# A change to a kernel

A Trainium2 kernel in raw Bass. Each change is traced through the code before it is run; then its result is given, and at the end why.

## The inputs

From the reference program:

~~~python
D_MODEL = 1024
BATCH = 1
SEQ = 512
DEPTH = 2
HEAD_DIM = 64
SWA_Q_HEADS = 8
SWA_KV_HEADS = 2
SWA_GROUP = SWA_Q_HEADS // SWA_KV_HEADS
SWA_WINDOW = 128
MOBA_HEADS = 8
MOBA_BLOCK = 256
MOBA_TOPK = 3
MOBA_Q_CHUNK = 128
HGRN_HEADS = 8
HGRN_DK = D_MODEL // HGRN_HEADS
HGRN_DV = D_MODEL // HGRN_HEADS
HGRN_WIDTH = HGRN_HEADS * HGRN_DK
HGRN_CHUNK = 64
D_FF = 2816
N_EVEN = (DEPTH + 1) // 2
N_ODD = DEPTH // 2
DEEPNORM_ALPHA = (2 * DEPTH) ** 0.25
DEEPNORM_BETA = (8 * DEPTH) ** -0.25
FFN_RES_WEIGHT = 0.5
LN_EPS = 1e-5
RMS_EPS = 1e-6
ATTN_SCALE = HEAD_DIM ** -0.5
SWA_Q_W = SWA_Q_HEADS * HEAD_DIM
SWA_KV_W = SWA_KV_HEADS * HEAD_DIM
MOBA_W = MOBA_HEADS * HEAD_DIM
EVEN_SPLITS = (SWA_Q_W, SWA_Q_W + SWA_KV_W, SWA_Q_W + 2 * SWA_KV_W,
               SWA_Q_W + 2 * SWA_KV_W + MOBA_W, SWA_Q_W + 2 * SWA_KV_W + 2 * MOBA_W)
EVEN_IN_WIDTH = SWA_Q_W + 2 * SWA_KV_W + 3 * MOBA_W
EVEN_OUT_WIDTH = SWA_Q_W + MOBA_W
_drawn_inputs = setup_inputs
def setup_inputs(seed: int = 0) -> dict:
    key = jax.random.key(seed)
    ks = jax.random.split(key, 13)
    f32 = jnp.float32
    def nrm(k, shape, scale):
        return jax.random.normal(k, shape, f32) * scale
    return {
        "x": nrm(ks[0], (BATCH, SEQ, D_MODEL), 1.0),
        "ffn_w1": nrm(ks[1], (DEPTH, 2, D_MODEL, D_FF), D_MODEL ** -0.5),
        "ffn_w3": nrm(ks[2], (DEPTH, 2, D_MODEL, D_FF), D_MODEL ** -0.5),
        "ffn_w2": nrm(ks[3], (DEPTH, 2, D_FF, D_MODEL), D_FF ** -0.5 * DEEPNORM_BETA),
        "ln_g": 1.0 + nrm(ks[4], (DEPTH, 3, D_MODEL), 0.02),
        "ln_b": nrm(ks[5], (DEPTH, 3, D_MODEL), 0.02),
        "attn_w_in": nrm(ks[6], (N_EVEN, D_MODEL, EVEN_IN_WIDTH), D_MODEL ** -0.5),
        "attn_sinks": nrm(ks[7], (N_EVEN, SWA_Q_HEADS), 1.0),
        "attn_w_out": nrm(ks[8], (N_EVEN, EVEN_OUT_WIDTH, D_MODEL), EVEN_OUT_WIDTH ** -0.5 * DEEPNORM_BETA),
        "hgrn_w_in": nrm(ks[9], (N_ODD, D_MODEL, 4 * HGRN_WIDTH), D_MODEL ** -0.5),
        "hgrn_norm_g": 1.0 + nrm(ks[10], (N_ODD, HGRN_DV), 0.02),
        "hgrn_w_out": nrm(ks[11], (N_ODD, HGRN_WIDTH, D_MODEL), HGRN_WIDTH ** -0.5 * DEEPNORM_BETA),
        "hgrn_lower_bounds": nrm(ks[12], (DEPTH, HGRN_WIDTH), 0.1),
    }
def setup_inputs(seed=0):
    import zlib
    import numpy as np
    out = dict(_drawn_inputs(seed))
    spreads = {}
    factors = {'attn_sinks': 8.0, 'hgrn_norm_g': 23.349, 'hgrn_lower_bounds': 8.0}
    for name, (base, spread) in spreads.items():
        noise = np.random.default_rng([zlib.crc32(name.encode()), seed]).standard_normal(out[name].shape)
        drawn = base * np.exp(spread * noise) if base else spread * noise
        out[name] = __import__('jax').numpy.asarray(drawn.astype(out[name].dtype))
    for name, factor in factors.items():
        out[name] = (out[name] * factor).astype(out[name].dtype)
    return out
~~~

## The kernel

This version passes the check below. Parts that the changes do not touch are left out, as marked.

~~~python
import numpy as np
import concourse.bass as bass
from concourse import mybir
from contextlib import ExitStack
F32 = mybir.dt.float32
F32R = mybir.dt.float32r
ALU = mybir.AluOpType
ACT = mybir.ActivationFunctionType
AX = mybir.AxisListType
P = 128
D = 1024
T = 512
DFF = 2816
NT = T // P
DC = D // P
GW = 256
NG = DFF // GW
SLAB = 2048
RING = 3
HALF = D // 2
# ... lines 21 to 27 left out
HALF_CHUNK = 64
FREE_AT_START = 4
HD = 64
# ... lines 31 to 34 left out
PHASES = [("ffn", (0, 0), (0, 0), 0.5), ("attn", 0, (0, 1), 1.0), ("ffn", (0, 1), (0, 2), 0.5),
          ("ffn", (1, 0), (1, 0), 0.5), ("hgrn", 0, (1, 1), 1.0), ("ffn", (1, 1), (1, 2), 0.5)]
# ... lines 37 to 39 left out
SIZES = {"ffn": (FFN_RING, 2, 3), "attn": (13, 4, 4), "hgrn": (20, 4, 4)}
PRODUCTS = ["P1", "P2", "P6", "P5", "P7", "P3", "P4"]
# ... lines 42 to 44 left out
RIGHT_USER = {RIGHT[name]: name for name in RIGHT}
RIGHT_HALF = {RIGHT[name]: i % 2 for i, name in enumerate(PRODUCTS)}
# ... lines 47 to 51 left out
ADDED = {"P1": 0, "P2": 2, "P6": 4, "P5": 6, "P7": 10, "P3": 14, "P4": 16}
N_ADDED = 18
def layout(phases):
    out, s, k, h = [], 0, 0, 0
    for ph in phases:
        out.append((s, k, h))
# ... lines 58 to 71 stand in the diff
def mixer_slabs(kind):
    first, between = MIXER_SLABS[kind]
    return first + [x for names in between for x in names] + [("down", 3)]
def mixer_blocks(kind):
    return 2 * sum(name != "down" for name, _ in mixer_slabs(kind))
def blocks_until(kind, name, group):
    slabs = mixer_slabs(kind)
    return 2 * sum(x[0] != "down" for x in slabs[:slabs.index((name, group)) + 1])
def held_quarter(kind, step):
    return step[0] == "quarter" and step[2] == 3 and step[1] == len(mixer_slabs(kind)) - 2
def mixer_schedule(kind):
    quarters = iter([("quarter", s, c) for s in range(2, len(mixer_slabs(kind)) - 1) for c in range(4)])
# ... lines 84 to 86 left out
    if kind == "attn":
        for u in range(3):
            steps += [("scores", u)] + ([("norm_probs", u - 1)] if u else []) + fill(1)
        for u in range(UNITS[4]):
            steps.append(("turn_probs", u))
            if u + 3 < UNITS[4]:
                steps.append(("scores", u + 3))
            if u + 2 < UNITS[4]:
                steps.append(("norm_probs", u + 2))
            steps += fill(FILLS[u][0])
            steps += [("values", u)] + fill(FILLS[u][1])
        return steps + fill(2)
    for g in range(4):
        own = [("level", g, a) for a in range(0 if g == 0 else 2, 8)] + [("turn_keys", g), ("updates", g)]
        n = 4 * len(MIXER_SLABS[kind][1][g]) - 4
        for at, step in enumerate(own):
            steps += [step] + fill(n * (at + 1) // len(own) - n * at // len(own))
        steps.append(("outputs", g))
        if g < 3:
            steps.append(("level", g + 1, 0))
        steps += fill(1) + [("norm", g)] + fill(1)
        if g < 3:
# ... lines 109 to 120 stand in the diff
def attention_unit(u):
    if u < UNITS[2]:
        return u // 2, SWA_UNITS[u % 2], u % 2, u % 2 == 1
    v = u - UNITS[2]
    return 4 + v // 3, MOBA_UNITS[v % 3], v % 3, v % 3 == 2
def unit_blocks(u):
# ... lines 127 to 129 left out
def build_trunk(nc, x_in, w1, w3, w2, ln_g, ln_b, aw_in, sinks, aw_out, hw_in, hnorm, hw_out, lbs_in, out,
                phases=None):
    phases = PHASES if phases is None else phases
# ... lines 133 to 135 left out
    slot_of, spare_slot, free = {}, {}, [0, 1, 2]
    for n, ph in enumerate(phases):
        s0 = bases[n][0]
        if ph[0] == "ffn":
            spare_slot[n] = free[2]
            for i in range(FFN_RING):
                slot_of[s0 + i] = free[i] if i < RING else free[1 - i % 2] if i < UPS else free[(i + 1 - UPS) % RING - 2]
# ... lines 143 to 147 left out
    before = [[p[0] for p in phases[:n] if p[0] != "ffn"] for n in range(len(phases))]
    block_base = [sum(mixer_blocks(kind) for kind in kinds) for kinds in before]
    out_base = [8 * kinds.count("hgrn") for kinds in before]
    with ExitStack() as ctx:
# ... lines 152 to 155 left out
        raw = sb("raw", [P, RING, SLAB])
        w_hi = sb("w_hi", [P, RING, SLAB], F32R)
        w_lo = sb("w_lo", [P, RING, SLAB], F32R)
        x = sb("x", [P, NT, D])
        xt_hi = sb("xt_hi", [P, DC, T], F32R)
        xt_lo = sb("xt_lo", [P, DC, T], F32R)
# ... lines 162 to 218 left out
        values = cut(2, NT, GW)
        out_gate = cut(2, NT, GW)
# ... lines 221 to 257 left out
        raw_landed = [sem(f"raw_landed{i}") for i in range(RING)]
        hi_ready = sem("hi_ready")
        lo_ready = sem("lo_ready")
# ... lines 261 to 296 left out
        proj_done = sem("proj_done")
        proj_kept = sem("proj_kept")
# ... lines 299 to 337 left out
        raw_free, w_free, raw_loads = {}, {}, {}
        last_raw, last_w, n_loads = {}, {}, [0] * RING
        for n, ph in enumerate(phases):
            s0, f = bases[n][0], ffn_index[n]
            names = mixer_slabs(ph[0]) if ph[0] != "ffn" else [None] * FFN_RING
            blocks, downs = block_base[n], bases[n][1]
            for i, name in enumerate(names):
                s, slot = s0 + i, slot_of[s0 + i]
                if name is None and i == UPS:
# ... lines 347 to 353 stand in the diff
                    g = min(i // 2, NG - 1)
                    last_w[slot] = (up3_done if i % 2 or i > UPS else up1_done, 2 * (NG * f + g) + 2)
                elif name is None and i == UPS + 2:
                    last_w[slot] = first_down_of_two, f + 1
                    downs += 1
                elif name is None or name[0] == "down":
                    last_w[slot] = y_done, 8 * (downs + 1) + 4 * (name == ("down", 2))
# ... lines 361 to 367 stand in the diff
                return [part[:].rearrange("p j t -> p (j t)")[:, k * T:(k + 1) * T].rearrange("p (j t) -> p j t", j=2)
                        for part in (h_hi, h_lo)]
            return a_hi[:, k - 2], a_lo[:, k - 2]
        def left_source(name):
            first, second = slice(0, T // 2), slice(T // 2, T)
            return {"A11": hid[:, :, first], "A21": hid[:, :, second], "A12": hid_odd[:, :, first],
                    "A22": hid_odd[:, :, second], "S1": left_sum1[:], "S2": hid[:, :, first],
                    "S3": hid[:, :, second], "S4": hid_odd[:, :, first]}[name]
        def right_parts(n, name):
            cols = slice(RIGHT_HALF[name] * SLAB // 2, (RIGHT_HALF[name] + 1) * SLAB // 2)
            return [part[:, spare_slot[n], cols].rearrange("p (c n) -> p c n", c=2) for part in (w_hi, w_lo)]
        def right_source(n, name):
# ... lines 380 to 382 left out
            slab = raw_odd[:] if slab else raw[:, spare_slot[n]]
            return slab.rearrange("p (c n) -> p c n", c=2)[:, :, half * HALF:(half + 1) * HALF]
        def right_free(f, p, name):
            at = PRODUCTS.index(RIGHT_USER[name])
            if at >= 2:
                return product_done, product_count(f, p, PRODUCTS[at - 2])
            if p:
                return product_done, product_count(f, p - 1, ("P4", "P3")[at])
# ... lines 391 to 393 left out
            return 2 * s + j if s < 2 else j
        block = ctx.enter_context(nc.Block())
        @block.sync
        def _(sp):
            def load_slab(s, src):
                if raw_free[s]:
# ... lines 400 to 405 stand in the diff
                else:
                    sp.wait_ge(lo_ready, bases[n][0] + 3)
                sp.dma_start(raw[:, spare_slot[n], :].rearrange("p (c n) -> p c n", n=D), src).then_inc(even_landed, 16)
            def load_odd(n, f, p, src):
                if p:
                    sp.wait_ge(right_lo_ready, right_count(f, p - 1, "T4"))
                elif n:
                    sp.wait_ge(ln_done, NT * n)
                sp.dma_start(raw_odd[:].rearrange("p (c n) -> p c n", n=D), src).then_inc(odd_landed, 16)
            def load_params(n):
                l, k = phases[n][2]
                if n:
                    sp.wait_ge(ln_done, NT * n)
                sp.dma_start(lng[:], ln_g[l, k:k + 1, :].broadcast_to([P, D])).then_inc(par_loaded[0], 16)
                sp.dma_start(lnb[:], ln_b[l, k:k + 1, :].broadcast_to([P, D])).then_inc(par_loaded[1], 16)
            def up_slab(w, g):
                return w[:, g * GW:(g + 1) * GW].rearrange("(c p) n -> p c n", p=P)
            def down_slab(w, g):
                return w[g * GW:(g + 1) * GW, :].rearrange("(c p) n -> p c n", p=P)
            def load_x(t):
                sp.dma_start(x[:, t, :], x_in[0, t * P:(t + 1) * P, :]).then_inc(x_loaded[t], 16)
            def load_x_half(t, half, landed):
                cols = slice(half * HALF, (half + 1) * HALF)
                sp.dma_start(x[:, t, cols], x_in[0, t * P:(t + 1) * P, cols]).then_inc(landed, 16)
            def load_first_half(half, src, landed):
                dst = raw[:, 0, half * SLAB // 2:(half + 1) * SLAB // 2]
                sp.dma_start(dst.rearrange("p (c n) -> p c n", n=GW),
                             src[:, half * DC // 2:(half + 1) * DC // 2, :]).then_inc(landed, 16)
            def load_small():
                sp.dma_start(sink_b[:], sinks[0:1, :].broadcast_to([P, 8])).then_inc(small_loaded, 16)
                sp.dma_start(norm_col[:], hnorm.rearrange("o p -> p o")).then_inc(small_loaded, 16)
                sp.dma_start(lb_rows[:], lbs_in.rearrange("l (h k) -> (l h) k", k=P)).then_inc(small_loaded, 16)
            for t in range(2):
                load_x_half(t, 0, x_half_loaded[t])
            for n, (kind, wi, _, _) in enumerate(phases):
# ... lines 441 to 471 left out
                            load_slab(s0 + 4 * p + 9, up_slab(b, 2 * p + 4))
                            load_odd(n, fi, p + 1, down_slab(c, 2 * p + 3))
                    for i, src in enumerate((down_slab(c, NG - 3), up_slab(b, NG - 1), down_slab(c, NG - 2),
                                             down_slab(c, NG - 1))):
                        load_slab(s0 + UPS + i, src)
                else:
# ... lines 478 to 483 stand in the diff
                                   "kb": moba + 512 + (g - 2) * GW, "vb": moba + 1024 + (g - 2) * GW}
                            src = down_slab(aw_out[0], g) if name == "down" else \
                                aw_in[0][:, col[name]:col[name] + GW].rearrange("(c p) n -> p c n", p=P)
                        else:
                            src = down_slab(hw_out[0], g) if name == "down" else \
                                hw_in[0][:, HGRN_PART[name] * D + g * GW:HGRN_PART[name] * D + (g + 1) * GW]\
                                .rearrange("(c p) n -> p c n", p=P)
                        load_slab(s0 + s, src)
            for t in range(NT - 1):
                sp.wait_ge(ln_done, NT * last_phase + t + 1)
                sp.dma_start(out[0, t * P:(t + 1) * P, :], x[:, t, :]).then_inc(out_stored, 16)
            for half in range(2):
                cols = slice(half * HALF, (half + 1) * HALF)
                sp.wait_ge(ln_done, NT * last_phase + NT + half)
                sp.dma_start(out[0, (NT - 1) * P:T, cols], x[:, NT - 1, cols]).then_inc(out_stored, 16)
            sp.wait_ge(out_stored, 16 * (NT + 1))
        @block.gpsimd
        def _(pool):
# ... lines 502 to 521 left out
            def attention_tables():
                for table, tiles in [(dist_swa, SWA_UNITS[0] + SWA_UNITS[1])] + list(zip(dist_moba, MOBA_UNITS)):
                    at = 0
# ... lines 525 to 534 left out
            def low(s):
                pool.wait_ge(hi_ready, s + 1)
                for part in range(4):
                    cols = slice(part * SLAB // 4, (part + 1) * SLAB // 4)
                    op = pool.tensor_tensor(w_lo[:, slot_of[s], cols], raw[:, slot_of[s], cols],
                                            w_hi[:, slot_of[s], cols].bitcast(F32), ALU.subtract)
                op.then_inc(lo_ready, 1)
# ... lines 542 to 551 left out
            pool.wait_ge(lo_ready, 2)
            low(2)
            for n, (kind, _, _, _) in enumerate(phases):
                s0 = bases[n][0]
                if kind == "ffn":
                    for j in range(RING, FFN_RING):
# ... lines 558 to 563 left out
                        norm_powers(n, tiles)
                        if n == last_phase and j == 0:
                            shift(n, tiles)
                else:
                    slabs, plan = mixer_slabs(kind), mixer_schedule(kind)
                    if kind == "attn":
# ... lines 570 to 576 stand in the diff
                            pool.tensor_tensor(rms[:], rms_in[:], neghalf[:], ALU.pow).then_inc(rms_ready, 1)
                        for s in split_at.get(at, ()):
                            if s <= len(slabs) and s0 + s < n_slabs:
                                low(s0 + s)
                    for j, tiles in ((0, (0, 1)), (1, (2, 3)), (2, ())):
                        if j and n < last_phase:
                            pool.wait_ge(ln_done, NT * n + 2 * j)
                            low(s0 + len(slabs) + j)
                        norm_powers(n, tiles)
        @block.scalar
        def _(act):
            def high(s):
                act.wait_ge(raw_landed[slot_of[s]], raw_loads[s])
                if w_free[s]:
                    act.wait_ge(*w_free[s])
                act.activation(w_hi[:, slot_of[s], :], raw[:, slot_of[s], :], ACT.Copy).then_inc(hi_ready, 1)
            def turn_high(turn, t):
                for b in range(2):
                    act.wait_ge(turn_done, 8 * turn + 2 * t + b + 1)
                    act.activation(xt_hi[:, 4 * b:4 * b + 4, t * P:(t + 1) * P],
                                   bank[4 + 2 * (t % 2) + b].rearrange("p (c n) -> p c n", n=P),
                                   ACT.Copy).then_inc(xt_hi_done, 1)
            def gates(G):
                for j in range(2):
# ... lines 601 to 603 left out
                    act.activation(gate[:, j, :], bank[j][:], ACT.Silu).then_inc(gate_done, 1)
            def left_high(f, p, name):
# ... lines 606 to 611 left out
                act.activation(left_parts(name)[0], left_source(name), ACT.Copy).then_inc(left_hi_ready, 1)
            def right_high(n, f, p, name):
# ... lines 614 to 618 left out
                act.activation(right_parts(n, name)[0], right_source(n, name), ACT.Copy).then_inc(right_hi_ready, 1)
            def hid_high(src, G, used, count):
                for j in range(2):
                    act.wait_ge(hid_done, 2 * G + j + 1)
                    act.wait_ge(used, count)
                    act.activation(h_hi[:, j, :], src[:, j, :], ACT.Copy).then_inc(h_hi_done, 1)
# ... lines 625 to 630 left out
            def first_turn_high(b):
                for t in range(2):
                    act.wait_ge(turn_done, 2 * b + t + 1)
                    act.activation(xt_hi[:, 4 * b:4 * b + 4, t * P:(t + 1) * P],
                                   bank[4 + 2 * t + b].rearrange("p (c n) -> p c n", n=P),
                                   ACT.Copy).then_inc(xt_hi_done, 1)
            first_turn_high(0)
            act.wait_ge(raw_half_landed, 16)
            act.activation(w_hi[:, 0, 0:SLAB // 2], raw[:, 0, 0:SLAB // 2], ACT.Copy).then_inc(hi_half_ready, 1)
            first_turn_high(1)
            act.wait_ge(raw_landed[0], 16)
            act.activation(w_hi[:, 0, SLAB // 2:SLAB], raw[:, 0, SLAB // 2:SLAB], ACT.Copy).then_inc(hi_ready, 1)
# ... lines 643 to 647 left out
            act.activation(lb_t[:].rearrange("p l h -> p (l h)"), bank[4][:, 0:16], ACT.Copy).then_inc(lb_exp, 1)
            act.wait_ge(set_up, 2)
            act.activation(lb_e[:], lb_t[:], ACT.Exp).then_inc(lb_exp, 1)
            def keep_block(kind, slabs, s, j, block):
                name, g = slabs[s]
                src = bank[proj_bank(s, j)]
                two_tiles = src.rearrange("p (t n) -> p t n", n=GW)
                act.wait_ge(proj_done, block + 1)
                if name == "q" and kind == "attn":
                    op = act.activation(q_t[:, g % 2, j, :], src, ACT.Copy, scale=SCALE)
                elif name == "kv" and j == 0:
                    act.activation(k_swa[0:HD, 0, :], src[0:HD, :], ACT.Copy).then_inc(kv_halves, 1)
                    op = act.activation(k_swa[HD:P, 1, :], src[HD:P, :], ACT.Copy)
                elif name == "kv":
                    op = act.activation(v_swa, src.rearrange("p (t n) -> p t n", n=P), ACT.Copy)
                elif name == "kb":
                    op = act.activation(k_moba[:, g % 2, j, :], src, ACT.Copy)
                elif name == "vb":
                    op = act.activation(v_moba[g % 2][:, 2 * j:2 * j + 2, :], two_tiles, ACT.Copy)
                elif name == "f":
                    if g:
                        act.wait_ge(keys_ready, 2 * (g - 1) + j + 1)
                    act.activation(sig_pos[:, j, :], src, ACT.Sigmoid)
# ... lines 671 to 680 stand in the diff
                    act.dma_start(k_swa[HD:P, 0, :], k_swa[0:HD, 0, :]).then_inc(kv_copied[0], 16)
                    act.wait_ge(proj_kept, block + 1)
                    act.dma_start(k_swa[0:HD, 1, :], k_swa[HD:P, 1, :]).then_inc(kv_copied[1], 16)
            def exponentials(u):
                pair, tiles, _, _ = attention_unit(u)
                act.wait_ge(neg_max_ready, u + 1)
                at = 0
                for i in range(2):
                    head = 2 * pair + i
                    for n_, (tile, keys) in enumerate(tiles):
                        part = probs[u % 3][:, at:at + len(keys) * P]
# ... lines 692 to 694 left out
                        at += len(keys) * P
# ... lines 696 to 699 left out
            def probs_first_bank(u):
                act.wait_ge(probs_turned, u + 1)
                act.activation(probs_t[:, u % 2, 0:4 * P], bank[4], ACT.Copy).then_inc(probs_t_act, 1)
            def pair_out_high(pair, K0):
                g, j = divmod(pair, 2)
                act.wait_ge(pair_done, pair + 1)
                src, dst = bank[6 + j], (odd_hi if g % 2 else h_hi)[:, j, :]
                if g == 3:
                    src, dst = src.rearrange("p (c n) -> p c n", c=2), last_h(xt_hi, j)
                elif g == 2:
                    act.wait_ge(y_done, 8 * (K0 + 1))
                act.activation(dst, src, ACT.Copy).then_inc(h_hi_done, 1)
            def turned_out_high(outs, K, last):
                if not outs:
                    act.wait_ge(small_loaded, 48)
                for j in range(2):
                    act.wait_ge(out_turned, outs + j + 1)
                    src, dst = bank[4 + j], h_hi[:, j, :]
                    if last:
                        src, dst = src.rearrange("p (c n) -> p c n", c=2), last_h(xt_hi, j)
                    elif K:
                        act.wait_ge(y_done, 8 * K)
                    act.activation(dst, src, ACT.Copy, scale=norm_col[:]).then_inc(h_hi_done, 1)
            for n, (kind, _, _, _) in enumerate(phases):
                s0, K0, H0 = bases[n]
                if kind == "ffn":
# ... lines 726 to 765 left out
                    for j in range(2):
                        act.wait_ge(hid_done, 2 * (G0 + NG))
                        act.activation(last_h(xt_hi, j), hid[:, j, :].rearrange("p (c n) -> p c n", c=2),
                                       ACT.Copy).then_inc(h_hi_done, 1)
                    if n < last_phase:
                        high(s0 + FFN_RING)
                        high(s0 + FFN_RING + 1)
                else:
                    slabs, plan = mixer_slabs(kind), mixer_schedule(kind)
                    block, outs = block_base[n], out_base[n]
                    for s in range(2):
                        for j in range(2):
# ... lines 778 to 784 stand in the diff
                            if name != "down" and step[2] % 2 == 1:
                                keep_block(kind, slabs, step[1], step[2] // 2, block)
                                block += 1
                        elif step[0] == "scores":
                            exponentials(step[1])
                        elif step[0] == "turn_probs":
                            probs_first_bank(step[1])
                        elif step[0] == "values" and attention_unit(step[1])[3]:
                            pair_out_high(attention_unit(step[1])[0], K0)
                        elif step[0] == "turn_keys":
                            for h in range(2):
                                act.wait_ge(keys_turned, 2 * step[1] + h + 1)
                                act.activation(keys_tok[:, h, :], bank[4 + h], ACT.Copy).then_inc(keys_tok_ready, 1)
                        elif step[0] == "outputs":
# ... lines 799 to 803 left out
                        elif step[0] == "turn_out":
# ... lines 805 to 810 left out
            for t in range(2):
                act.wait_ge(centred, NT * last_phase + t + 1)
                act.wait_ge(rstd_ready, NT * last_phase + t + 1)
                act.activation(x[:, t, :], x[:, t, :], ACT.Copy, scale=rstd[:, t:t + 1]).then_inc(scaled, 1)
        @block.vector
        def _(dve):
            def turn_low(turn, t):
                for b in range(2):
                    dve.wait_ge(xt_hi_done, 8 * turn + 2 * t + b + 1)
                    part = (slice(None), slice(4 * b, 4 * b + 4), slice(t * P, (t + 1) * P))
                    dve.tensor_tensor(xt_lo[part], bank[4 + 2 * (t % 2) + b].rearrange("p (c n) -> p c n", n=P),
                                      xt_hi[part].bitcast(F32), ALU.subtract).then_inc(xt_lo_done, 1)
            def hiddens(G):
                dst = (hid, hid_odd)[G % NG % 2]
                for j in range(2):
                    dve.wait_ge(gate_done, 2 * G + j + 1)
                    dve.wait_ge(up3_done, 2 * G + j + 1)
                    dve.tensor_tensor(dst[:, j, :], bank[2 + j][:], gate[:, j, :], ALU.mult).then_inc(hid_done, 1)
# ... lines 829 to 880 left out
            def combine_kept(f):
                def add(dst, src):
                    dve.tensor_tensor(dst, dst, src, ALU.add).then_inc(kept_combined, 1)
# ... lines 884 to 942 left out
            def norm_probs(u):
# ... lines 944 to 953 left out
                at = 0
# ... lines 955 to 967 left out
            def decays_and_keys(g, j, first_block):
                head = 2 * g + j
                dve.wait_ge(proj_kept, first_block + blocks_until("hgrn", "f", g) - 1 + j)
# ... lines 971 to 974 left out
            def level(g, a):
                q_, k_, par = qp[:, g % 2], ks[:, g % 2], g % 2
                dve.wait_ge(level_done, 8 * g + a + 1)
                if a == 0:
                    for i in range(2):
                        rows = slice(i * HALF_CHUNK, (i + 1) * HALF_CHUNK)
# ... lines 981 to 1004 left out
                else:
                    n_ = HALF_CHUNK // (2 * m)
                    for i in range(2):
                        rows = slice(i * HALF_CHUNK, (i + 1) * HALF_CHUNK)
                        dst = within_halves[rows, :, i, :].rearrange("p x (b two e) -> p x b two e", two=2, e=m)[:, :, :, 1, :]
                        own = pair_mask[rows, a - 1, i * HALF_CHUNK // 2:(i + 1) * HALF_CHUNK // 2]
                        op = dve.copy_predicated(dst, own.rearrange("p (b e) -> p b e", e=m)[:, None, :, :]
                                                 .broadcast_to([HALF_CHUNK, 8, n_, m]),
                                                 bank[2 + a % 2][rows, 0:8 * HALF_CHUNK // 2]
# ... lines 1014 to 1027 left out
                    if c < 2:
                        then(op)
                op.then_inc(states_ready, 1)
            def mean_squares(g):
                dve.wait_ge(squares_done, 2 * g + 2)
                then(dve.tensor_reduce(mean_sq[:], squares, AX.X, ALU.add))
# ... lines 1034 to 1040 stand in the diff
                        op = dve.scalar_tensor_tensor(
                            out=normed[:, t, h * P:(h + 1) * P],
                            in0=bank[4 + t // 2][:, (t % 2) * GW + h * P:(t % 2) * GW + (h + 1) * P],
                            scalar=rms[:, 2 * t + h:2 * t + h + 1], in1=out_gate[:, g % 2, t, h * P:(h + 1) * P],
                            op0=ALU.mult, op1=ALU.mult)
                op.then_inc(normed_ready, 1)
            def turned_out_low(g, H0):
                for j in range(2):
                    dve.wait_ge(h_hi_done, 2 * (H0 + g) + j + 1)
                    src, high_, low_ = bank[4 + j], h_hi[:, j, :], h_lo[:, j, :]
                    if g == 3:
                        src, high_, low_ = (src.rearrange("p (c n) -> p c n", c=2), last_h(xt_hi, j), last_h(xt_lo, j))
                    dve.scalar_tensor_tensor(out=low_, in0=src, scalar=norm_col[:], in1=high_.bitcast(F32),
                                             op0=ALU.mult, op1=ALU.subtract).then_inc(h_lo_done, 1)
            def last_down_and_norm(n, K, weight):
# ... lines 1056 to 1082 left out
                def normalise_halves(t):
                    dve.wait_ge(rstd_ready, NT * n + t + 1)
                    for half in range(2):
                        cols = slice(half * HALF, (half + 1) * HALF)
                        dve.scalar_tensor_tensor(out=x[:, t, cols], in0=x[:, t, cols], scalar=rstd[:, t:t + 1],
                                                 in1=lnb[:, cols], op0=ALU.mult, op1=ALU.add).then_inc(ln_done, 1)
# ... lines 1089 to 1121 left out
            def first_low(s):
                dve.wait_ge(hi_ready, s + 1)
                dve.tensor_tensor(w_lo[:, s, :], raw[:, s, :], w_hi[:, s, :].bitcast(F32),
                                  ALU.subtract).then_inc(lo_ready, 1)
            def first_turn_low(b):
                for t in range(2):
                    dve.wait_ge(xt_hi_done, 2 * b + t + 1)
                    part = (slice(None), slice(4 * b, 4 * b + 4), slice(t * P, (t + 1) * P))
                    dve.tensor_tensor(xt_lo[part], bank[4 + 2 * t + b].rearrange("p (c n) -> p c n", n=P),
                                      xt_hi[part].bitcast(F32), ALU.subtract).then_inc(xt_lo_done, 1)
            def first_low_half(half, ready, done):
                dve.wait_ge(ready, 1)
                cols = slice(half * SLAB // 2, (half + 1) * SLAB // 2)
# ... lines 1135 to 1161 left out
            for n, (kind, _, _, weight) in enumerate(phases):
                s0, K0, H0 = bases[n]
                if kind == "ffn":
# ... lines 1165 to 1210 left out
                    for j in range(2):
                        dve.wait_ge(h_hi_done, 2 * (H0 + 2) + j + 1)
                        dve.tensor_tensor(last_h(xt_lo, j), hid[:, j, :].rearrange("p (c n) -> p c n", c=2),
                                          last_h(xt_hi, j).bitcast(F32), ALU.subtract).then_inc(h_lo_done, 1)
                    last_down_and_norm(n, K0 + 1, weight)
                else:
                    slabs, plan = mixer_slabs(kind), mixer_schedule(kind)
# ... lines 1218 to 1255 left out
        def _(pe):
            def three(out_, w, xs, first, last):
                pe.matmul(out_, w[0], xs[0], start=first, stop=False)
                pe.matmul(out_, w[0], xs[1], start=False, stop=False)
                return pe.matmul(out_, w[1], xs[0], start=False, stop=last)
            def features(out_, slot, j, tok, first_slab=False):
                for c in range(DC):
                    if first_slab and c == DC // 2:
                        pe.wait_ge(lo_ready, 1)
                        pe.wait_ge(xt_lo_done, 4)
                    cols = slice(c * GW + j * P, c * GW + (j + 1) * P)
# ... lines 1267 to 1281 left out
            def up(s, G, done, freed, b0):
                pe.wait_ge(lo_ready, s + 1)
                for j in range(2):
                    pe.wait_ge(freed, 2 * G - 1 + j)
                    features(bank[b0 + j], slot_of[s], j, slice(0, T)).then_inc(done, 1)
            def product(n, f, p, name, b0):
# ... lines 1288 to 1291 left out
                at = PRODUCTS.index(name)
                q, last_user = (p, PRODUCTS[at - 2]) if at >= 2 else (p - 1, ("P4", "P3")[at])
                for t in range(2):
                    tok = slice(t * P, (t + 1) * P)
# ... lines 1296 to 1305 left out
            def begin(n, first_two):
                K = bases[n][1]
# ... lines 1308 to 1318 left out
                else:
# ... lines 1320 to 1322 left out
                    pe.wait_ge(lo_ready, bases[n][0] + 1)
# ... lines 1324 to 1328 left out
                pe.wait_ge(lo_ready, bases[n][0] + 2)
# ... lines 1330 to 1341 left out
            def down(s, K, H):
# ... lines 1343 to 1351 left out
            def down_quarter(s, K, H, t, banks, last=False, odd=False):
                slot = slot_of[s]
                if t == 0:
                    pe.wait_ge(lo_ready, s + 1)
                    pe.wait_ge(h_lo_done, 2 * H + 2)
                for k in (2 * t, 2 * t + 1):
# ... lines 1358 to 1360 left out
                    for c in range(2):
                        cols = slice(c * D + half * HALF, c * D + (half + 1) * HALF)
# ... lines 1363 to 1365 left out
            def end_mixer(s, K, H):
                def quarter(t, which, first, last):
                    slot = slot_of[s + which]
                    for half in range(2):
                        if which and t < 2:
                            pe.wait_ge(y_added, FREE_AT_START + 8 * (K - 1) + min(5 + 2 * t + half, 6))
                        for c in range(2):
                            cols = slice(c * D + half * HALF, c * D + (half + 1) * HALF)
# ... lines 1374 to 1376 left out
                pe.wait_ge(lo_ready, s + 2)
# ... lines 1378 to 1383 left out
            def last_downs(n, s, K, H):
                def part(which, tiles):
                    slot = slot_of[s + which]
                    for t in tiles:
                        for half in range(2):
                            for c in range(2):
                                cols = slice(c * D + half * HALF, c * D + (half + 1) * HALF)
# ... lines 1391 to 1396 left out
                pe.wait_ge(lo_ready, s + 1)
# ... lines 1398 to 1400 left out
                pe.wait_ge(lo_ready, s + 2)
# ... lines 1402 to 1410 left out
            def token_tiles(out_, slot, tiles, n_, first_col):
                for t in tiles:
                    at = t * n_ % T
                    tok = slice(t * P, (t + 1) * P)
                    for c in range(DC):
                        cols = slice(c * GW + first_col, c * GW + first_col + n_)
                        mm = three(out_[:, at:at + n_], (xt_hi[:, c, tok], xt_lo[:, c, tok]),
                                   (w_hi[:, slot, cols], w_lo[:, slot, cols]), c == 0, c == DC - 1)
                return mm
            def mixer_first_two(s0, slabs):
                def first_two(s, half, tiles):
                    for j in tiles:
                        out_ = bank[proj_bank(s, j)]
                        if slabs[s][0] == "kv" and j == 1:
                            mm = token_tiles(out_, slot_of[s0 + s], [2 * half, 2 * half + 1], P, P)
                        else:
                            tok = slice(half * T // 2, (half + 1) * T // 2)
                            mm = features(out_[:, tok], slot_of[s0 + s], j, tok)
                        if half:
                            mm.then_inc(proj_done, 1)
                return first_two
            def ffn_first_two(s0):
                def first_two(s, half, tiles):
                    tok = slice(half * T // 2, (half + 1) * T // 2)
                    for j in tiles:
                        mm = features(bank[2 * s + j][:, tok], slot_of[s0 + s], j, tok,
                                      s0 + s + half + j == 0)
                        if half:
# ... lines 1439 to 1453 stand in the diff
                                   (xt_hi[:, c, :], xt_lo[:, c, :]), c == 0, c == DC - 1)
                else:
                    mm = token_tiles(out_, slot, [2 * j + half], GW, 0)
                if half == 1:
                    mm.then_inc(proj_done, 1)
            def scores(u, blocks_needed):
# ... lines 1460 to 1463 left out
                pe.wait_ge(proj_kept, blocks_needed)
# ... lines 1465 to 1467 left out
                at = 0
                for tile, keys in tiles:
                    for i in range(2):
                        rows = slice(i * HD, (i + 1) * HD)
                        kt = k_swa[rows, g, :] if pair < 4 else k_moba[rows, g % 2, pair % 2, :]
                        mm = pe.matmul(psum[:, (2 + i) * T + at:(2 + i) * T + at + len(keys) * P],
                                       q_t[rows, g % 2, pair % 2, tile * P:(tile + 1) * P],
# ... lines 1475 to 1477 left out
            def turn_probs(u):
                blocks = 2 * unit_blocks(u)
# ... lines 1480 to 1487 left out
            def weigh_values(u, blocks_needed, H0):
                pair, tiles, _, ends = attention_unit(u)
                pe.wait_ge(proj_kept, blocks_needed)
# ... lines 1491 to 1495 left out
                for tile, keys in tiles:
                    for key in keys:
                        for i in range(2):
# ... lines 1499 to 1501 left out
                            at = (i * unit_blocks(u) + b) * P
# ... lines 1503 to 1507 left out
            def level_products(g, a, blocks_needed):
                if a == 0:
                    pe.wait_ge(proj_kept, blocks_needed)
# ... lines 1511 to 1516 left out
                for x_ in range(8):
                    h, c = divmod(x_, 4)
                    for i in range(1 if m == HALF_CHUNK else 2):
# ... lines 1520 to 1527 left out
                        out_ = bank[2 + a % 2][i * HALF_CHUNK:(i + 1) * HALF_CHUNK, x_ * n_:(x_ + 1) * n_]
                        mm = pe.matmul(out_, ks[:, g % 2, h, keys], rhs, start=True, stop=True)
# ... lines 1530 to 1537 left out
                    mm.then_inc(keys_turned, 1)
            def updates(g, blocks_needed):
                pe.wait_ge(level_merged, 7 * g + 7)
                pe.wait_ge(keys_tok_ready, 2 * g + 2)
                pe.wait_ge(proj_kept, blocks_needed)
                for h in range(2):
                    for c in range(3):
                        mm = pe.matmul(bank[2 + h][:, c * P:(c + 1) * P], keys_tok[:, h, c * P:(c + 1) * P],
                                       values[:, g % 2, c, h * P:(h + 1) * P], start=True, stop=True)
                mm.then_inc(updates_done, 1)
            def outputs(g):
                pe.wait_ge(states_ready, g + 1)
                for c in range(4):
                    for h in range(2):
                        out_ = bank[4 + c // 2][:, (c % 2) * GW + h * P:(c % 2) * GW + (h + 1) * P]
                        chunk = slice(c * P, (c + 1) * P)
                        mm = pe.matmul(out_, within[:, h, chunk], values[:, g % 2, c, h * P:(h + 1) * P],
                                       start=True, stop=c == 0)
                        if c:
                            mm = pe.matmul(out_, qp[:, g % 2, h, chunk], state[:, h, c - 1, :], start=False, stop=True)
                    if c % 2:
                        mm.then_inc(outputs_done, 1)
            def turn_out(src):
# ... lines 1561 to 1565 left out
            for n, (kind, _, _, _) in enumerate(phases):
                s0, K0, H0 = bases[n]
                if kind == "ffn":
# ... lines 1569 to 1573 left out
                    for p in range(NP):
                        G = G0 + 2 * p + 2
# ... lines 1576 to 1586 left out
                    G = G0 + NG - 1
# ... lines 1588 to 1592 left out
                else:
                    slabs, plan = mixer_slabs(kind), mixer_schedule(kind)
                    banks = bank[0:2] if kind == "attn" else bank[6:8]
                    first = block_base[n]
                    block = first + 4
                    begin(n, mixer_first_two(s0, slabs))
                    for step in plan:
                        what, g = step[0], step[1]
                        if what == "quarter":
# ... lines 1602 to 1604 left out
                            elif name == "down":
                                if step[2] == 0 and kind == "attn":
                                    pe.wait_ge(proj_kept, block)
                                down_quarter(s0 + step[1], K0 + group, H0 + group, step[2], banks,
                                             odd=kind == "attn" and group == 1)
                            else:
                                if kind == "attn" and step[2] == 0:
                                    downs = sum(x[0] == "down" for x in slabs[:step[1]])
# ... lines 1613 to 1615 left out
                        elif what == "norm_probs":
                            pass
                        elif what == "scores":
                            group = attention_unit(step[1])[0] // 2
                            scores(step[1], first + blocks_until(kind, "q", group))
                        elif what == "turn_probs":
                            turn_probs(step[1])
                        elif what == "values":
                            group = attention_unit(step[1])[0] // 2
                            weigh_values(step[1], first + (blocks_until(kind, "vb", group) if group > 1 else 2), H0)
                        elif what == "level":
                            level_products(g, step[2], first + blocks_until(kind, "q", g))
# ... lines 1628 to 1634 stand in the diff
                            pass
                        else:
                            pe.wait_ge(normed_ready, g + 1)
                            turn_out(normed)
                    end_mixer(s0 + len(slabs) - 2, K0 + 3, H0 + 3)
_INS = ["x", "ffn_w1", "ffn_w3", "ffn_w2", "ln_g", "ln_b", "attn_w_in", "attn_sinks", "attn_w_out",
        "hgrn_w_in", "hgrn_norm_g", "hgrn_w_out", "hgrn_lower_bounds"]
def kernel(**inputs):
# ... lines 1643 to 1646 left out
    for name in _INS:
        a = np.ascontiguousarray(inputs[name])
        arrays[f"in_{name}"] = a
        args.append(nc.dram_tensor(f"in_{name}", a.shape, mybir.dt.from_np(a.dtype), kind="ExternalInput").ap())
    args.append(nc.dram_tensor("out_x", (1, T, D), F32, kind="ExternalOutput").ap())
    build_trunk(nc, *args)
    return run_bass_kernel_spmd(nc, [arrays], core_ids=[0]).results[0]["out_x"]
~~~

## The check

Each version is built for the chip and then run in the instruction-level simulator with its race detector on. The run must end, and the outputs must be finite and agree with the reference within bounds. A version can fail by a data race, a semaphore race, a deadlock, NaN or inf, wrong values, a read of memory that it has not written, or a refusal by the build. The simulator fills memory that was never written with NaN and refuses most reads of bytes that still belong to an earlier tile. The race detector takes semaphore waits and drains, with what follows from them, as order. Queue order serves between TensorE's matmuls and transposes, except in the row-tile case below; on another engine it does not order a compute instruction's write after an earlier compute instruction's read, whatever the distance. It also counts as data races, when nothing orders them, two engines on one PSUM bank and 32-partition quadrant, reads included; two matmuls from different row tiles of one tiling mode into one bank and quadrant; and two Pool instructions in which different Q7 cores both read or both write the same 16 partitions, the cores being counted from each operand's start partition. A wait on an engine's compute instruction covers its earlier compute instructions. Most reads of SBUF or PSUM bytes last written under another tensor's name are refused, padding included.

## Change 1, to the kernel above

~~~diff
--- before.py
+++ after.py
@@ -58,14 +58,16 @@
         sizes = SIZES[ph[0]]
         s, k, h = s + sizes[0], k + sizes[1], h + sizes[2]
     return out, s
-HGRN_PART = {"q": 0, "f": 1, "v": 2, "g": 3}
+HGRN_PART = {"q": 0, "f": 1}
+VG_HALF = {"vg0": 0, "vg1": 1}
 MIXER_SLABS = {
     "attn": ([("kv", 0), ("q", 0)],
              [[("q", 1), ("kb", 2), ("q", 2), ("vb", 2), ("down", 0), ("kb", 3), ("q", 3), ("vb", 3), ("down", 1),
                ("down", 2)]]),
     "hgrn": ([("f", 0), ("q", 0)],
-             [[("v", 0), ("g", 0), ("f", 1), ("q", 1), ("g", 1)], [("v", 1), ("down", 0), ("f", 2), ("q", 2), ("g", 2)],
-              [("v", 2), ("f", 3), ("q", 3), ("down", 1)], [("v", 3), ("g", 3), ("down", 2)]]),
+             [[("vg0", 0), ("vg1", 0), ("f", 1), ("q", 1), ("vg0", 1)],
+              [("vg1", 1), ("down", 0), ("f", 2), ("q", 2), ("vg0", 2)],
+              [("vg1", 2), ("f", 3), ("q", 3), ("down", 1)], [("vg0", 3), ("vg1", 3), ("down", 2)]]),
 }
 UNITS = [0, 4, 8, 14, 20]
 FILLS = {u: (1, (0, 1, 1, 1, 2, 1, 2, 1, 2, 1, 2)[u] if u < 11 else int(u == 12)) for u in range(UNITS[4])}
@@ -109,12 +111,13 @@
             steps.append(("level", g + 1, 1))
         steps += fill(2) + [("turn_out", g)] if g < 3 else [("turn_out", g)] + fill(2)
     return steps
-def splits(plan, urgent, reach):
+def splits(plan, slabs, urgent, reach):
     out = {}
     for at, step in enumerate(plan):
-        if step[0] == "quarter" and step[2] == 3:
+        if step[0] == "quarter" and step[2] == 3 and slabs[step[1]][0] != "vg0":
             near = [i for i in range(at + 1, min(at + 1 + reach, len(plan))) if plan[i][0] in urgent]
-            out.setdefault(near[0] if near else at, []).append(step[1] + RING)
+            freed = [step[1] - 1, step[1]] if slabs[step[1]][0] == "vg1" else [step[1]]
+            out.setdefault(near[0] if near else at, []).extend(s + RING for s in freed)
     return out
 SWA_UNITS = [[(0, [0]), (1, [0, 1])], [(2, [1, 2]), (3, [2, 3])]]
 MOBA_UNITS = [[(0, [0]), (1, [0, 1])], [(2, [0, 1, 2])], [(3, [0, 1, 2, 3])]]
@@ -347,7 +350,7 @@
                     last_raw[slot] = right_lo_ready, right_count(f, NP - 1, "T2")
                     last_w[slot] = product_done, product_count(f, NP - 1, "P4")
                 raw_free[s], w_free[s] = last_raw.get(slot), last_w.get(slot)
-                n_loads[slot] += 1
+                n_loads[slot] += 2 if name is not None and name[0] in VG_HALF else 1
                 raw_loads[s] = 16 * n_loads[slot]
                 last_raw[slot] = lo_ready, s + 1
                 if name is None and (i < UPS or i == UPS + 1):
@@ -361,7 +364,7 @@
                     downs += name is not None
                 else:
                     blocks += 2
-                    last_w[slot] = proj_done, blocks
+                    last_w[slot] = proj_done, blocks + 2 * (name[0] == "vg0")
         def left_parts(name):
             k = LEFT_SLOT[name]
             if k < 2:
@@ -400,6 +403,14 @@
                     sp.wait_ge(*raw_free[s])
                 dst = raw[:, slot_of[s], :]
                 sp.dma_start(dst.rearrange("p (c n) -> p c n", n=src.shape[-1]), src).then_inc(raw_landed[slot_of[s]], 16)
+            def load_vg(s, half, g):
+                sp.wait_ge(*raw_free[s])
+                dst = raw[:, slot_of[s], :].rearrange("p (c n) -> p c n", n=2 * GW)
+                rows = hw_in[0].rearrange("(c p) n -> p c n", p=P)[:, 4 * half:4 * half + 4, :]
+                for k in range(2):
+                    first = (2 + k) * D + g * GW
+                    sp.dma_start(dst[:, :, k * GW:(k + 1) * GW],
+                                 rows[:, :, first:first + GW]).then_inc(raw_landed[slot_of[s]], 16)
             def load_even(n, f, p, src):
                 if p:
                     sp.wait_ge(right_lo_ready, right_count(f, p - 1, "T2"))
@@ -478,6 +489,9 @@
                     for s, (name, g) in enumerate(mixer_slabs(kind)):
                         if s == RING:
                             load_params(n)
+                        if name in VG_HALF:
+                            load_vg(s0 + s, VG_HALF[name], g)
+                            continue
                         if kind == "attn":
                             swa, moba = 8 * HD, 8 * HD + 4 * HD
                             col = {"q": g * GW if g < 2 else moba + (g - 2) * GW, "kv": swa,
@@ -570,7 +584,7 @@
                         attention_tables()
                     low(s0 + RING)
                     low(s0 + RING + 1)
-                    split_at = splits(plan, ("outputs",), 2)
+                    split_at = splits(plan, slabs, ("outputs",), 2)
                     for at, step in enumerate(plan):
                         if step[0] == "outputs":
                             pool.wait_ge(rms_asked, step[1] + 1)
@@ -671,10 +685,10 @@
                     op = act.activation(sig_neg[:, j, :], src, ACT.Sigmoid, scale=-1.0)
                 elif name == "q":
                     op = act.activation(qp[:, g % 2, j, :], src, ACT.Silu)
-                elif name == "g":
-                    op = act.activation(out_gate[:, g % 2, 2 * j:2 * j + 2, :], two_tiles, ACT.Silu)
                 else:
-                    op = act.activation(values[:, g % 2, 2 * j:2 * j + 2, :], two_tiles, ACT.Copy)
+                    t = 2 * VG_HALF[name] + j
+                    act.activation(values[:, g % 2, t, :], src[:, 0:GW], ACT.Copy)
+                    op = act.activation(out_gate[:, g % 2, t, :], src[:, GW:2 * GW], ACT.Silu)
                 op.then_inc(proj_kept, 1)
                 if name == "kv" and j == 0:
                     act.wait_ge(kv_halves, 1)
@@ -778,7 +792,7 @@
                             keep_block(kind, slabs, s, j, block)
                             block += 1
                         high(s0 + s + RING)
-                    split_at = splits(plan, ("turn_out", "outputs"), 1)
+                    split_at = splits(plan, slabs, ("turn_out", "outputs"), 1)
                     for at, step in enumerate(plan):
                         if step[0] == "quarter":
                             name = slabs[step[1]][0]
@@ -1034,7 +1048,7 @@
                 dve.tensor_scalar(rms_in[:], mean_sq[:], 1.0 / P, RMS_EPS, ALU.mult, ALU.add).then_inc(rms_asked, 1)
             def norm_outputs(g, first_block):
                 dve.wait_ge(rms_ready, g + 1)
-                dve.wait_ge(proj_kept, first_block + blocks_until("hgrn", "g", g))
+                dve.wait_ge(proj_kept, first_block + blocks_until("hgrn", "vg1", g))
                 dve.wait_ge(keys_tok_ready, 2 * g + 2)
                 for t in range(NT):
                     for h in range(2):
@@ -1439,15 +1453,25 @@
                             mm.then_inc((up1_done, up3_done)[s], 1)
                 return first_two
             def projected(s, name, quarter, block):
-                slot = slot_of[s]
                 j, half = divmod(quarter, 2)
+                first = s - VG_HALF.get(name, 0)
+                slot = slot_of[first + half] if name in VG_HALF else slot_of[s]
                 if quarter == 0:
                     pe.wait_ge(lo_ready, s + 1)
+                if name == "vg0" and quarter == 1:
+                    pe.wait_ge(lo_ready, s + 2)
                 if half == 0:
                     pe.wait_ge(proj_kept, block - 1)
                 out_ = bank[j]
-                token_major = name in ("v", "g", "vb")
-                if not token_major:
+                if name in VG_HALF:
+                    t = 2 * VG_HALF[name] + j
+                    tok = slice(t * P, (t + 1) * P)
+                    for c in range(DC // 2):
+                        cols = slice(c * 2 * GW, (c + 1) * 2 * GW)
+                        c_ = half * DC // 2 + c
+                        mm = three(out_, (xt_hi[:, c_, tok], xt_lo[:, c_, tok]), (w_hi[:, slot, cols], w_lo[:, slot, cols]),
+                                   c_ == 0, c_ == DC - 1)
+                elif name != "vb":
                     for c in range(4 * half, 4 * half + 4):
                         cols = slice(c * GW + j * P, c * GW + (j + 1) * P)
                         mm = three(out_, (w_hi[:, slot, cols], w_lo[:, slot, cols]),
@@ -1628,7 +1652,7 @@
                         elif what == "turn_keys":
                             turn_keys(g, H0 + g)
                         elif what == "updates":
-                            updates(g, first + blocks_until(kind, "v", g))
+                            updates(g, first + blocks_until(kind, "vg1", g))
                         elif what == "outputs":
                             outputs(g)
                         elif what == "norm":
~~~

### Trace

1. Hunks, in order.
 - `HGRN_PART` loses v and g; `VG_HALF` is new; the hgrn slab list uses `vg0`/`vg1` pairs. This touches slab indices and block counts.
 - `splits` takes `slabs`, emits nothing at a `vg0` step and two slabs at a `vg1` step. This orders `high` and `low`, hence `hi_ready` and `lo_ready`.
 - `n_loads[slot] += 2` for vg slabs: `raw_landed` targets.
 - `last_w` of `vg0` gets two more blocks: waits before `w_hi` is overwritten.
 - `load_vg`: two DMAs into one `raw` slot.
 - The load loop calls it. The Pool `splits` call gains an argument.
 - `keep_block`: one bank now feeds both `values` and `out_gate`.
 - The ACT `splits` call gains an argument.
 - `norm_outputs` waits for `("vg1", g)` instead of `("g", g)`.
 - `projected`: vg blocks contract over two slots into `bank[j]`.
 - `updates` waits for `("vg1", g)` instead of `("v", g)`.

2. Slab list. The hgrn slabs are 0 f0, 1 q0, 2 vg0/0, 3 vg1/0, 4 f1, 5 q1, 6 vg0/1, 7 vg1/1, 8 down0, 9 f2, 10 q2, 11 vg0/2, 12 vg1/2, 13 f3, 14 q3, 15 down1, 16 vg0/3, 17 vg1/3, 18 down2, 19 down3. That is 20, matching `SIZES["hgrn"]` = (20, 4, 4). Non-down slabs number 16, so there are 32 blocks, as before.

3. `load_vg` shapes. `dst` is [128, 4, 512] over 2048 columns; each DMA writes [128, 4, 256] from chunks 4·half to 4·half+3 and columns 2048+256g (v) or 3072+256g (g). The two DMAs fill the slot without overlap. Can one DMA's partial increments satisfy the wait? `raw_loads` is 16 times the count including both, so `high` waits for the full 32 extra. The Trainium skill's page on DMA says only the full count means that all data landed, and the full sum of both is what is awaited. The next load into that slot waits for `lo_ready`, which follows `high`. No gap here.

4. Ring order. Slab s+3 reuses the slot of s. For the pair (2, 3) the weights of both are read until vg1's last quarter.
 - `vg0` 2 has `last_w` = blocks+2, which is the end of `vg1`, and `splits` delays slab 5 to the step of slab 3. The lists are: step 3 → 5, 6; step 4 → 7; step 5 → 8; step 6 → none; step 7 → 9, 10; steps 8, 9, 10 → 11, 12, 13; step 12 → 14, 15; steps 13, 14, 15 → 16, 17, 18; step 17 → 19, 20; step 18 → 21, cut off in Pool's loop by `s <= len(slabs)`.
 - Does step 6 quarter 1, waiting for `s + 2` = slab 7, find it? Slab 7 is issued at step 4. Slab 17, needed at step 16, is issued at step 14. The order stays 5, 6, 7, and so on, so the ring does not cycle.

5. `projected` for vg. `j, half = divmod(quarter, 2)`; token tile t = 2·VG_HALF + j. For `vg0`, `first = s`; for `vg1`, `first = s - 1`; the slot is that of `first + half`. Half 0 covers chunks 0–3 and half 1 chunks 4–7, with `c_ == 0` starting and `c_ == 7` stopping. The output is 512 fp32 columns, exactly one bank. `cols` = 512 wide at c·512, matching the layout of step 3. Values and addressing come out right. `half == 0` waits `proj_kept` at `block - 1`, keeping the previous user of `bank[j]` out.

6. `keep_block`. Both activations read `bank[j]` after `proj_done`, and only the second increments `proj_kept`; a wait on it covers the first. `values[:, g % 2, t]` of group 2 is written from slab 11 on, whose quarters PE issues after `outputs(0)`; ACT's wait on `proj_done` for those blocks puts the rewrite after the old reads by PE. Both outputs are SBUF buffers ACT already wrote.

7. `norm_outputs` waits for `blocks_until("hgrn", "vg1", g)`; DVE only waits on ACT here. Whether it can be met depends on PE's position, taken next.

8. `updates`. Formerly it waited for the v slab alone; now it waits for the second slab of the pair. Does every group's `vg1` precede `updates(g)` in PE's program? `mixer_schedule` puts `n = 4 * len(...) - 4` quarters behind the own steps, each fill coming after its step.
 - g=0: own has 10 steps, n = 16; before `updates`, 16·9//10 = 14 quarters. The pair needs 8. Met.
 - g=1: own 8, n = 16; 14 quarters before it. `vg1` 1 is the first 4 of the group. Met.
 - g=2: n = 12; 12·7//8 = 10, needing 4. Met.
 - g=3: the list has 3 slabs, n = 8, own is levels 2–7, `turn_keys`, `updates`; 8·7//8 = 7 quarters precede `updates`. The pair needs 8.

9. Could a surplus from earlier supply the eighth? The fill lines 84 to 86 are left out, so the supply is counted. Quarters run over s = 2..18: 17·4 = 68. Consumption per group is n + 1 + 1 + 2: 20, 20, 16, 12, total 68. For attn the supply is 10·4 = 40 and the fills are 3 + 20 + 15 + 2 = 40. Both tally with no quarter taken in advance, so group 3 starts at slab 16 quarter 0.

10. Following group 3 on PE: level 2 then 16.0, level 3 then 16.1, level 4 then 16.2, level 5 then 16.3, level 6 then 17.0, level 7 then 17.1, `turn_keys` then 17.2, then `updates(3)`, and only after it 17.3. `updates(3)` executes `pe.wait_ge(proj_kept, blocks_needed)` with `first + blocks_until(kind, "vg1", 3)` = first + 32. Block 32 is j=1 of slab 17. Its `proj_done` comes from `if half == 1: mm.then_inc(proj_done, 1)` in quarter 3, that is 17.3. `proj_kept` for it follows `act.wait_ge(proj_done, block + 1)`. So PE stands at a wait whose increment needs a matmul behind it in its own stream; `proj_kept` stays at first + 31. Formerly the target was v3, slab 16, complete after four quarters, so seven sufficed.

11. Weighing. The stall at `updates(3)` of the hgrn phase is certain on every schedule, since it is a program-order cycle of PE and ACT. The load, ring, bank and overwrite checks show no earlier fault. The forecast is a deadlock at that wait, with 17.3 never issued.

Verdict before the run: it deadlocks (chance of passing: 4 in 100).

### Result

The version deadlocked.

~~~text
DeadlockException: Deadlock detected!
simulate(): machine quiescent with 65 timeline(s) still parked — deadlock:
  core 0 I-1096: parked on SemWait { wait: SyncWait { sync_type: semaphore, id: 180, ant_name: Some("rms_asked"), wait_mode: sem_ge_imm, wait_value: Some(4), wait_reg: None }, receive_overhead_ns: 35 }
  core 0 I-15296: parked on SemWait { wait: SyncWait { sync_type: semaphore, id: 154, ant_name: Some("proj_kept"), wait_mode: sem_ge_imm, wait_value: Some(50), wait_reg: None }, receive_overhead_ns: 29 }
[cut]
~~~

## Trying a fix

Step 10 found it: `proj_kept` 50 is 18 + 32, awaited in `updates(3)` before 17.3; `rms_asked` 4 follows from it. `updates` reads only tiles 0 to 2, so block 31 suffices; `outputs`, issued after 17.3, reads tile 3 and must wait for block 32.

~~~diff
--- before.py
+++ after.py
@@ -1570,6 +1570,7 @@
                                        values[:, g % 2, c, h * P:(h + 1) * P], start=True, stop=True)
                 mm.then_inc(updates_done, 1)
-            def outputs(g):
+            def outputs(g, blocks_needed):
                 pe.wait_ge(states_ready, g + 1)
+                pe.wait_ge(proj_kept, blocks_needed)
                 for c in range(4):
                     for h in range(2):
@@ -1653,7 +1654,7 @@
                             turn_keys(g, H0 + g)
                         elif what == "updates":
-                            updates(g, first + blocks_until(kind, "vg1", g))
+                            updates(g, first + blocks_until(kind, "vg1", g) - 1)
                         elif what == "outputs":
-                            outputs(g)
+                            outputs(g, first + blocks_until(kind, "vg1", g))
                         elif what == "norm":
                             pass
~~~

Quarter 17.1 completes block 31 before `updates(3)`, and 17.3 completes block 32 before `outputs(3)`, so both waits can be met. ACT keeps block 32 ahead of its own `outputs` step. The new wait restores the order for tile 3 of `values`. What remains is a race or wrong value in the new loads or paired slabs that the deadlock hid; the traced ring and buffer orders make that unlikely. Chance of passing: 87 in 100.

The patched version passed the check.

The run confirms that both waits can be met and shows no second fault behind the stall (simulator only, not run on a chip). The patch cures the fault: each wait asks for the blocks whose `values` tiles its matmuls read. It gives up no part of the change; in `outputs` the products of tiles 0 to 2 also stand behind the wait that tile 3 needs. The printed lines show no other place to mend.

## Why change 1 failed

The rule is in the code: a wait must not need an increment that depends on a later instruction of the same engine's stream. Before the change `updates(3)` waited for the v slab alone, whose four quarters all precede it. A chip would hang too: the Trainium skill's page on hangs names unsatisfiable semaphore waits as a cause (not run on a chip).

The trace in hindsight. The forecast was right. Step 10 decided it, on the quarter counts of steps 8 and 9, which recount to 7 before `updates(3)`, 68 and 40. Step 7 is false in "DVE only waits on ACT here": `dve.wait_ge(rms_ready, g + 1)` waits on Pool's increment. Step 4 is inexact in that the weights of both slabs are read until the last quarter of `vg1`: the slot of `vg0` is last read in quarter 2 of `vg1`, and the wait for the end of `vg1` covers that read. Step 9 rested on left-out lines for how many quarters a `fill` takes; the stall agrees with it. The passing run of the patched version supports steps 3 to 6 on loads, ring order and addressing, in the simulator.

To carry over. When a change makes a wait ask for a later count, check in the engine's own program order, for every group, that all the instructions on which that count depends precede the wait, and see which tiles the waiting step reads.
